# A change to a kernel

A Trainium2 kernel in raw Bass. Each change is traced through the code before it is run; then its result is given, and at the end why.

## The inputs

From the reference program:

~~~python
D_MODEL = 1024
BATCH = 1
SEQ = 256
DEPTH = 2
MLSTM_INNER = 2 * D_MODEL
MLSTM_HEADS = 4
MLSTM_HEAD_DIM = MLSTM_INNER // MLSTM_HEADS
MLSTM_CONV = 4
QKV_BLOCK = 4
MLSTM_CHUNK = 128
S5_GROUP = 16
S5_GROUPS = D_MODEL // S5_GROUP
S5_STATE = 64
S5_CHUNK = 128
DT_MIN = 0.001
DT_MAX = 0.1
D_FF = 2816
N_EXPERTS = 8
TOP_K = 2
N_EVEN = (DEPTH + 1) // 2
N_ODD = DEPTH // 2
DEEPNORM_ALPHA = (2 * DEPTH) ** 0.25
DEEPNORM_BETA = (8 * DEPTH) ** -0.25
LN_EPS = 1e-5
GRID_W = 64
CTX_LEN = 256
N_MIXERS = 3
EPS = 1e-6
ROPE_BASE = 10000.0
Q_BLOCK = 128
N_MOD = 6
MLA_HEADS = 8
MLA_NOPE = 128
MLA_ROPE = 64
MLA_V = 128
MLA_Q_RANK = 384
MLA_KV_RANK = 256
HG_HEADS = 8
HG_DK = D_MODEL // HG_HEADS
HG_DV = D_MODEL // HG_HEADS
HG_CHUNK = 64
DF_HEADS = 8
DF_DQK = D_MODEL // (2 * DF_HEADS)
DF_DV = 2 * DF_DQK
D_FF_2 = -(-(8 * D_MODEL) // (3 * 256)) * 256
N_MLA = (DEPTH + N_MIXERS - 1) // N_MIXERS
N_HG = (DEPTH + N_MIXERS - 2) // N_MIXERS
N_DF = DEPTH // N_MIXERS
def setup_inputs(seed=0):
    out = dict(first_inputs(seed))
    for name, value in second_inputs(seed + 1).items():
        if name != "x":
            out[name + "_2"] = value
    return out
def setup_inputs(seed=0):
    import zlib
    import numpy as np
    out = dict(_drawn_inputs(seed))
    spreads = {}
    factors = {'ada_b': 3.279,
     'ln_mix_g': 2.729,
     'ln_mix_b': 2.83,
     'ln_ffn_g': 2.924,
     'ln_ffn_b': 2.824,
     'mlstm_conv_b': 6.962,
     'mlstm_norm_w': 8.0,
     'mlstm_skip': 8.0,
     's5_lambda_re': 64.0,
     's5_lambda_im': 40.512,
     's5_b_re': 64.0,
     's5_b_im': 64.0,
     's5_c_re': 46.016,
     's5_c_im': 64.0,
     's5_log_dt': 55.424,
     's5_b_glu': 6.132,
     'norm1_w_2': 7.053,
     'norm2_w_2': 6.452,
     'mla_q_norm_w_2': 8.0,
     'mla_kv_norm_w_2': 8.0,
     'mla_qn_w_2': 8.0,
     'mla_qr_w_2': 8.0,
     'mla_kn_w_2': 8.0,
     'mla_kr_w_2': 8.0,
     'hg_o_norm_w_2': 27.082}
    for name, (base, spread) in spreads.items():
        noise = np.random.default_rng([zlib.crc32(name.encode()), seed]).standard_normal(out[name].shape)
        drawn = base * np.exp(spread * noise) if base else spread * noise
        out[name] = jnp.asarray(drawn.astype(out[name].dtype))
    for name, factor in factors.items():
        out[name] = (out[name] * factor).astype(out[name].dtype)
    return out
~~~

## The kernel

This version passes the check below. Parts that the changes do not touch are left out, as marked.

~~~python
from contextlib import ExitStack
import numpy as np
import concourse.bass as bass
from concourse import mybir
P = 128
F32 = mybir.dt.float32
ALU = mybir.AluOpType
ACT = mybir.ActivationFunctionType
AX = mybir.AxisListType
D = 1024
T = 256
DC = D // P
# ... lines 13 to 15 left out
DI = 2 * D
IC = DI // P
NH = 4
DH = DI // NH
HC = DH // P
# ... lines 21 to 34 left out
RING = 6
SLOT = 2048
NB = 4
BANK = 512
LEVELS = [64, 32, 16, 8, 4, 2, 1]
ADA_STAGES = {"a": (0, 6), "b": (6, 18), "c": (24, 24)}
def shape_constants():
    p = np.arange(P)
    parts = {}
    def put(name, a):
        full = np.zeros((P, a.shape[1]), np.float32)
        full[: a.shape[0]] = a
        parts[name] = full
    put("ident", np.eye(P))
    put("ones", np.ones((P, P)))
    put("block4", (p[:, None] // 4 == np.arange(32)[None]).astype(np.float32))
# ... lines 51 to 56 stand in the diff
    rows = T // 64
    row = np.repeat(np.arange(rows, dtype=np.float32), 64)
    col = np.tile(np.arange(64, dtype=np.float32), rows)
    inv = np.power(np.float32(10000.0), -np.arange(0, 32, 2, dtype=np.float32) / np.float32(32)).astype(np.float32)
    ar, ac = row[:, None] * inv, col[:, None] * inv
# ... lines 62 to 75 left out
    masks.append(np.eye(P, dtype=bool))
    put("levels", np.concatenate(masks, 1).astype(np.float32))
    put("earlier", (p[:, None] < p[None]).astype(np.float32))
    put("slots", np.tile(p[None], (P, 1)))
# ... lines 80 to 92 left out
    order = [("gate", 0), ("up", 0)]
# ... lines 94 to 127 left out
ATTN_SEQ = attention_sequence()
TILES = [("ada_a", 12), ("m_in", 16), ("ada_b", 36), ("m_out", 8), ("ffn0", 3 * FSTEPS), ("ada_c", 48), ("glu", 8),
# ... lines 130 to 137 stand in the diff
        ("moe", 2 * FSTEPS * NE), ("ln3", 2), ("ctxT", 4), ("rms0", 1),
        ("mla_seq", len(MLA_SEQ)), ("rope", AH + 1), ("attn", len(ATTN_SEQ)), ("mla_o", 8), ("rms1", 1),
# ... lines 140 to 142 left out
def build_program(nc, w, const, out):
    _, cols = shape_constants()
    tile_of, job_of = reserve(TILES), reserve(JOBS)
    with ExitStack() as ctx:
        signals = {}
        def S(name):
            if name not in signals:
                signals[name] = ctx.enter_context(nc.semaphore(name))
            return signals[name]
        def sb(name, shape, scope=ctx):
            return scope.enter_context(nc.sbuf_tensor(name, shape, F32))
        loaded = [S(f"slot_loaded{i}") for i in range(RING)]
        tile_begun = S("tile_begun")
        bank_full = [S(f"bank_full{i}") for i in range(NB)]
        bank_out = [S(f"bank_out{i}") for i in range(NB)]
        psum = ctx.enter_context(nc.psum_tensor("psum", [P, 8, BANK], F32))
        ring = sb("ring", [P, RING, SLOT])
        cst = sb("cst", [P, const.shape[1] - 2 * P])
        prow = sb("prow", [P, 5, P])
        par = sb("par", [P, 5 * P])
        xT = sb("xT", [P, DC, T])
# ... lines 164 to 167 left out
        stat = sb("stat", [P, 2, T])
        zeros = sb("zeros", [P, P])
        router_w = sb("router_w", [P, DC, NE])
        one = sb("one", [P, 3])
        ln_eps, rms_eps = one[:, 1:2], one[:, 2:3]
        def c_(name):
            a, b = cols[name]
            return cst[:, a:b]
        ident, ones = c_("ident"), c_("ones")
# ... lines 177 to 180 left out
        def wait_tile(pe, t, it=None, per=0):
            pe.wait_ge(loaded[t % RING], val(16 * (t // RING + 1), it, 16 * (per // RING)))
        def wait_free(pe, j, it=None, per=0):
            if it is not None or j // NB > 0:
                pe.wait_ge(bank_out[j % NB], val(j // NB, it, per // NB))
        def wait_full(eng, j, it=None, per=0):
            eng.wait_ge(bank_full[j % NB], val(j // NB + 1, it, per // NB))
        def full(ins, j):
            ins.then_inc(bank_full[j % NB], 1)
        def out_of(ins, j):
            ins.then_inc(bank_out[j % NB], 1)
        def wait_out(eng, j, it=None, per=0):
            eng.wait_ge(bank_out[j % NB], val(j // NB + 1, it, per // NB))
        def bank(j):
            return psum[:, j % NB, :]
# ... lines 196 to 248 left out
        def col(name, k=0, n=1):
            a = prow_at[name] + k
            return par[:, a:a + n]
        act_in = sb("act_in", [P, DC, T])
        first = ctx.enter_context(ExitStack())
        xm = sb("xm", [P, IC, T + 4], first)
        zs = sb("zs", [P, IC, T], first)
        work = ExitStack()
        xc = sb("xc", [P, IC, T], work)
        qk = sb("qk", [P, IC, 2, T], work)
        vbuf = sb("vbuf", [P, 2, DI], work)
        bd = sb("bd", [P, 3, IC, P], work)
        qkv_small = sb("qkv_small", [P, 3, IC, 4], work)
        wgates = sb("wgates", [P, 3 * IC, 2 * NH], work)
# ... lines 263 to 270 stand in the diff
        nm = bd[:, 0].rearrange("p c o -> p (c o)").rearrange("p (h k t) -> p h k t", h=NH, k=2)
# ... lines 272 to 277 stand in the diff
        hid = zs[:, 0:4].rearrange("p (b a) t -> p b a t", a=2)
        sil = zs[:, 4:8].rearrange("p (b a) t -> p b a t", a=2)
# ... lines 280 to 379 left out
        def _(sp):
            def load(t, width, shape, src, it=None, per=0):
                if it is not None or t >= RING:
                    sp.wait_ge(tile_begun, val(t - RING + 2, it, per))
# ... lines 384 to 386 left out
                sp.dma_start(dst, src).then_inc(loaded[t % RING], 16)
            def load_cols(t, mat, n0, n, k0=0, kc=DC, it=None, per=0):
                src = mat[k0 * P:(k0 + kc) * P].rearrange("(c p) n -> p c n", p=P)[:, :, bass.ds(n0, n)]
                load(t, kc * n, [("p (c n) -> p c n", dict(c=kc))], src, it, per)
# ... lines 391 to 415 left out
            def stage_prep():
                sp.dma_start(cst[:], const[:, 0:cst.shape[1]]).then_inc(S("params_in"), 16)
# ... lines 418 to 421 left out
                for i, name in enumerate(("mlstm_wq", "mlstm_wk", "mlstm_wv")):
                    src = w[name][0].rearrange("(c n) i o -> (n i) c o", n=32)
                    sp.dma_start(qkv_small[:, i], src).then_inc(S("mlstm_small_in"), 16)
                sp.dma_start(wgates[:], w["mlstm_w_gates"][0].rearrange("(c p) g -> p c g", p=P)
                             ).then_inc(S("mlstm_small_in"), 16)
            def stage_ada0():
                ada(tile_of["ada_a"], w["ada_w"][0], 0, 12)
            def stage_mlstm():
                t0 = tile_of["m_in"]
                for j in range(16):
                    load_cols(t0 + j, w["mlstm_w_in"][0], 256 * j, 256)
                ada(tile_of["ada_b"], w["ada_w"][0], 12 * 256, 12)
# ... lines 434 to 440 stand in the diff
            def stage_s5():
                sp.dma_start(order_[:], const[:, cst.shape[1]:].rearrange("p (i s) -> p i s", i=2)
# ... lines 443 to 445 left out
                t0, glu = tile_of["glu"], w["s5_w_glu"][0]
# ... lines 447 to 478 left out
            def stage_ffn2():
                t0 = tile_of["ffn2"]
# ... lines 481 to 485 left out
                for i in range(12):
                    k0 = 4 * (i % 6)
# ... lines 488 to 518 left out
        def _(pe):
            def mm_pair(t, j, src, kc=DC, start=True, stop_=True, it=None, per_t=0, per_j=0, width=256):
# ... lines 521 to 523 left out
                for n in range(2):
                    for k in range(kc):
# ... lines 526 to 528 left out
                        if n == 0 and k == 0:
                            last.then_inc(tile_begun, 1)
                full(last, j)
            def stats(j, src, n, width=T, rows=P):
                wait_free(pe, j)
                for k in range(n):
                    last = pe.matmul(bank(j)[0:rows, 0:width], ones[0:rows, 0:rows], src(k), start=k == 0, stop=k == n - 1)
                full(last, j)
# ... lines 537 to 543 left out
            def ada_columns(stage, s, n):
                pe.wait_ge(S("mod_rows_out"), ADA_STAGES[stage][0] + s + 1)
# ... lines 546 to 551 left out
            def ada_step(stage, s, who, n):
# ... lines 553 to 562 left out
                for k in range(DC):
# ... lines 564 to 567 left out
                    if k in (0, DC - 1):
                        last.then_inc(tile_begun, 1)
# ... lines 570 to 576 left out
            def ffn(name, steps, ready):
                hid = ffn_bufs[name][0]
                t0, j0 = tile_of[name], job_of[name]
# ... lines 580 to 585 left out
                def down(t, i, it, last_step=False):
                    wait_tile(pe, t, it, 6)
                    wait_out(pe, j0 + 2 * i + 1, it, 4)
                    for n in range(DC):
                        for k in range(2):
                            last = pe.matmul(psum[:, NB + n // 2, (n % 2) * T:(n % 2 + 1) * T],
                                             ring[:, t % RING, k * D + n * P:k * D + (n + 1) * P],
                                             hid[:, i % 2, k], start=False, stop=last_step and k == 1,
                                             skip_group_check=True)
                            if n == 0 and k == 0:
                                last.then_inc(tile_begun, 1)
# ... lines 597 to 604 left out
            def stage_prep():
                pe.wait_ge(S("params_in"), 16 * (1 + len(prow_dmas)))
                for g in range(5):
                    turn(job_of["params"] + g, [prow[:, g, :]])
                pe.wait_ge(S("x_in"), 16)
                for g in range(4):
                    turn(job_of["xT"] + g, [xtok[:, a, (2 * g + d) * P:(2 * g + d + 1) * P]
                                            for d in range(2) for a in range(2)])
# ... lines 613 to 624 stand in the diff
                    wait_free(pe, j)
# ... lines 626 to 654 stand in the diff
                wait_free(pe, j)
                pe.wait_ge(S("gate_rows_ready"), 1)
                for a in range(2):
                    last = pe.matmul(bank(j)[:, a * NH:(a + 1) * NH], gate_rows[0:NH, 4, a * P:(a + 1) * P],
                                     ident[0:NH, 0:NH], start=True, stop=True)
                full(last, j)
                for h in range(NH):
                    j = job_of["m_rows"] + h
# ... lines 663 to 676 stand in the diff
                    for s in range(2):
                        for c in range(HC):
# ... lines 679 to 684 stand in the diff
                    wait_out(pe, job_of["m_v"] + 7)
                    for g in range(2):
                        wait_free(pe, j + 2 + g)
                        for e in range(2):
                            for s in range(2):
                                at = h * DH + (2 * g + e) * P
# ... lines 691 to 718 stand in the diff
                layer_norm(1)
            def stage_s5():
# ... lines 721 to 757 left out
            def stage_moe():
# ... lines 759 to 766 left out
                for g in range(4):
                    a, c0 = g // 2, 4 * (g % 2)
# ... lines 769 to 803 left out
                def experts(gathered):
                    t0, j0 = tile_of["moe"], job_of["moe"]
# ... lines 806 to 813 left out
                    def gate_or_up(t, j, u, it):
                        wait_tile(pe, t, it, per_t)
                        wait_free(pe, j, it, per_j)
                        for n in range(2):
                            for k in range(DC):
# ... lines 819 to 823 left out
                                if n == 0 and k == 0:
                                    last.then_inc(tile_begun, 1)
                        full(last, j)
                    def down(t, u, it):
# ... lines 828 to 830 left out
                        for k in range(2):
                            if gathered:
                                for n in range(2):
# ... lines 834 to 837 left out
                                    if n == 0 and k == 0:
                                        last.then_inc(tile_begun, 1)
                            else:
                                for n in range(DC):
# ... lines 842 to 844 left out
                                    if n == 0 and k == 0:
                                        last.then_inc(tile_begun, 1)
# ... lines 847 to 970 left out
            def stage_ffn2():
                rms2(1, [lambda k: rms_sq2[:, k, 0:T], lambda k: rms_sq2[:, k, T:T2]])
                pe.wait_ge(S("a2_ready"), 2)
                t0, j0 = tile_of["ffn2"], job_of["ffn2"]
# ... lines 975 to 988 left out
                for i in range(12):
                    t, k0 = t0 + 22 + i, 4 * (i % 6)
# ... lines 991 to 1004 left out
            def stage_hg():
# ... lines 1006 to 1014 left out
                for i in range(8):
# ... lines 1016 to 1019 left out
                    for a in range(2):
                        tok = (2 * (i % 2) + a) * P
                        for k in range(DC):
                            last = pe.matmul(bank(j)[:, a * T:(a + 1) * T], a2[:, k, tok:tok + P],
                                             ring[:, t % RING, k * 256:(k + 1) * 256], start=k == 0, stop=k == DC - 1)
                            if i % 2 == 0 and a == 0 and k == 0:
                                last.then_inc(tile_begun, 1)
# ... lines 1027 to 1050 left out
                for h in range(AH):
                    for d in range(2):
                        last = pe.matmul(o_at(h), state[:, d, h, T:T + P], ework[:, d, h], start=False, stop=False,
                                         skip_group_check=True)
# ... lines 1055 to 1115 left out
        def _(act):
            def root(j, dst, src, n, eps):
                wait_full(act, j)
                out_of(act.activation(dst, src, ACT.Sqrt, bias=eps[0:dst.shape[0]], scale=1.0 / n), j)
            def layer_norm(i):
                wait_out(act, job_of[f"ln{i}"])
                act.activation(sqr[:], res[:], ACT.Square).then_inc(S("ln_sq_ready"), 1)
                j = job_of[f"ln{i}"] + 1
                root(j, stat[:, 0], bank(j)[:, 0:T], D, ln_eps)
            def mod_rows_out(stage, s):
                act.wait_ge(tile_begun, tile_of[f"ada_{stage}"] + 2 * s + 2)
                act.activation(mod_rows, psum[:, 6, :], ACT.Copy).then_inc(S("mod_rows_out"), 1)
# ... lines 1128 to 1140 left out
            def stage_prep():
                wait_out(act, job_of["params"] + 4)
# ... lines 1143 to 1148 left out
            def stage_mlstm():
# ... lines 1150 to 1157 left out
                for c in range(IC):
                    act.wait_ge(S("conv_sum_ready"), c + 1)
                    act.activation(xc[:, c], xc[:, c], ACT.Silu, bias=col("mlstm_conv_b", c)).then_inc(S("conv_ready"), 1)
                    if c >= 2:
                        j = job_of["m_qk"] + c - 2
                        wait_full(act, j)
                        out_of(act.activation(qk[:, c - 2], bank(j).rearrange("p (a t) -> p a t", a=2), ACT.Copy), j)
                    if c % 2 and c >= 3:
                        mod_rows_out("b", c // 2 - 1)
                for c in range(IC - 2, IC):
                    j = job_of["m_qk"] + c
# ... lines 1169 to 1183 stand in the diff
                act.activation(gate_rows[0:NH, 6], gate_rows[0:NH, 6], ACT.Exp, scale=-1.0).then_inc(S("gate_rows_ready"), 1)
                for h in range(NH):
# ... lines 1186 to 1200 stand in the diff
                act.wait_ge(S("theta_ready"), 1)
                act.activation(sv[:, 3], sv[:, 3], ACT.Exp)
# ... lines 1203 to 1221 left out
            def stage_s5():
# ... lines 1223 to 1227 left out
                for i in range(4):
# ... lines 1229 to 1232 left out
                    for n in range(2):
                        last = act.activation(sil[:, i % 2, n], bank(j)[:, n * T:(n + 1) * T], ACT.Sigmoid,
                                              bias=col("s5_b_glu", DC + 2 * i + n))
                    out_of(last, j)
                layer_norm(2)
            def stage_moe():
# ... lines 1239 to 1254 left out
                def experts(gathered):
                    n_cols = SLOTS if gathered else T
                    def outputs(e, it):
                        act.wait_ge(S("hidden_free"), val(2 + FSTEPS * (e + 1), it, PAIR_STEPS))
                        act.activation(ye[:, 0:BANK], psum[:, NB, :], ACT.Copy)
                        act.activation(ye[:, BANK:D], psum[:, NB + 1, :], ACT.Copy).then_inc(S("ye_ready"), 1)
# ... lines 1261 to 1407 left out
        def _(dve):
# ... lines 1409 to 1413 left out
            def ada(count, l, c0, c1, at, n):
                dve.wait_ge(S("mods_full"), count)
                bias = col(f"ada_b{l}", c0, c1 - c0)[:, :, None].broadcast_to([P, c1 - c0, n])
# ... lines 1417 to 1453 left out
            def ffn_residual(m):
# ... lines 1455 to 1458 left out
                dve.scalar_tensor_tensor(res[:], xT[:], ALPHA, res[:], ALU.mult, ALU.add).then_inc(S("ln_sum_ready"), 1)
            def stage_prep():
# ... lines 1461 to 1466 left out
                for g in range(5):
                    j = job_of["params"] + g
                    wait_full(dve, j)
                    out_of(dve.tensor_copy(par[:, g * P:(g + 1) * P], bank(j)[:, 0:P]), j)
                for g in range(4):
# ... lines 1472 to 1477 stand in the diff
                    for c in range(IC):
# ... lines 1479 to 1484 stand in the diff
                modulate(0, 0, "mlstm_in_ready")
                for c in range(IC):
                    wait_out(dve, job_of["m_in"] + c // 2)
                    dve.tensor_scalar(xc[:, c], xm[:, c, 1:1 + T], col("conv_w", c), None, ALU.mult)
                    for k in range(1, CONV):
                        dve.drain()
# ... lines 1491 to 1507 stand in the diff
                dve.tensor_tensor_scan(g[0:NH, 3], g[0:NH, 7], g[0:NH, 1], 0.0, ALU.mult, ALU.add)
                dve.drain()
                dve.tensor_tensor(g[0:NH, 4], g[0:NH, 0], g[0:NH, 3], ALU.subtract)
                dve.drain()
                dve.tensor_tensor_scan(g[0:NH, 5], g[0:NH, 4], g[0:NH, 4], 0.0, ALU.max, ALU.max)
                dve.drain()
                dve.tensor_tensor(g[0:NH, 6], g[0:NH, 3], g[0:NH, 5], ALU.add)
                dve.tensor_scalar(g[0:NH, 5], g[0:NH, 5], -1.0, None, ALU.mult).then_inc(S("m_sum_ready"), 1)
                j = job_of["m_cT"]
                wait_full(dve, j)
                out_of(dve.tensor_copy(cT, bank(j)[:, 0:2 * NH].rearrange("p (s h) -> p s h", s=2)), j)
                wait_out(dve, job_of["m_qk"] + IC - 1)
                for h in range(NH):
# ... lines 1521 to 1540 stand in the diff
                    out_of(dve.scalar_tensor_tensor(recip_[:, 0], bank(j + 1)[:, 0:T], -1.0, recip_[:, 0],
                                                    ALU.mult, ALU.max), j + 1)
                    dve.drain()
                    dve.reciprocal(recip_[:, 1], recip_[:, 0])
                    dve.drain()
                    for g in range(2):
                        wait_full(dve, j + 2 + g)
# ... lines 1548 to 1574 stand in the diff
                    for n in range(2):
                        last = dve.tensor_scalar(res[:, 2 * g + n], bank(j)[:, n * T:(n + 1) * T],
                                                 mod1[:, 0, 16 + 2 * g + n, 0:1], None, ALU.mult)
                    out_of(last, j)
                dve.drain()
                dve.scalar_tensor_tensor(res[:], xT[:], ALPHA, res[:], ALU.mult, ALU.add).then_inc(S("ln_sum_ready"), 1)
# ... lines 1581 to 1629 left out
            def stage_s5():
# ... lines 1631 to 1643 left out
                def pair(c, i):
# ... lines 1645 to 1647 left out
                    dve.wait_ge(bank_full[j % NB], c + (j // NB + 1))
# ... lines 1649 to 1711 left out
                dve.scalar_tensor_tensor(res[:], xT[:], ALPHA, res[:], ALU.mult, ALU.add).then_inc(S("ln_sum_ready"), 1)
# ... lines 1713 to 1887 left out
            def stage_ffn2():
# ... lines 1889 to 1899 left out
                for half in range(2):
                    dve.wait_ge(S("ffn2_sum"), half + 1)
# ... lines 1902 to 1908 left out
            def stage_hg():
# ... lines 1910 to 1956 left out
                def att_out(n):
# ... lines 1958 to 1964 left out
                    else:
                        mask = c_("levels")[:, (lev - 1) * P:lev * P]
                        ins = dve.tensor_tensor(atts[n % 4], src, mask[:, None, :].broadcast_to([P, 4, P]), ALU.mult)
# ... lines 1968 to 2029 left out
        def _(pool):
            def bc(v, n):
                return v[:, :, None].broadcast_to([P, v.shape[1], n])
# ... lines 2033 to 2038 stand in the diff
            for i in range(2):
                step(bbar[:, i], bmat[:, i], bc(kr, SH), ALU.mult)
                step(btmp, bmat[:, 1 - i], bc(ki, SH), ALU.mult)
# ... lines 2042 to 2111 left out
def kernel(**inputs):
# ... lines 2113 to 2124 left out
    const = nc.dram_tensor("shape_constants", table.shape, F32, kind="ExternalInput").ap()
# ... lines 2126 to 2129 left out
~~~

## The check

Each version is built for the chip and then run in the instruction-level simulator with its race detector on. The run must end, and the outputs must be finite and agree with the reference within bounds. A version can fail by a data race, a semaphore race, a deadlock, NaN or inf, wrong values, a read of memory that it has not written, or a refusal by the build. The simulator fills memory that was never written with NaN and refuses most reads of bytes that still belong to an earlier tile. The race detector takes semaphore waits and drains, with what follows from them, as order. Queue order serves between TensorE's matmuls and transposes, except in the row-tile case below; on another engine it does not order a compute instruction's write after an earlier compute instruction's read, whatever the distance. It also counts as data races, when nothing orders them, two engines on one PSUM bank and 32-partition quadrant, reads included; two matmuls from different row tiles of one tiling mode into one bank and quadrant; and two Pool instructions in which different Q7 cores both read or both write the same 16 partitions, the cores being counted from each operand's start partition. A wait on an engine's compute instruction covers its earlier compute instructions. Most reads of SBUF or PSUM bytes last written under another tensor's name are refused, padding included.

## Change 1, to the kernel above

~~~diff
--- before.py
+++ after.py
@@ -51,6 +51,7 @@
     s = p[:, None, None] + P * np.arange(2)[None, :, None]
     put("causal", np.where(s <= np.arange(T)[None, None], 0.0, -1e30).reshape(P, 2 * T))
     put("partial", (p[:, None] % 32 == np.arange(2)[None]).astype(np.float32))
+    put("pick", (p[:, None] % 32 == np.arange(2 * NH)[None]).astype(np.float32))
     put("half", (p[:, None] // 64 == np.arange(2)[None]).astype(np.float32))
     put("parity", ((p[None] // SH) % 2 == p[:, None] // 64).astype(np.float32))
     put("before", np.tile((np.arange(NE)[None] < np.arange(NE)[:, None]).reshape(1, -1), (P, 1)))
@@ -130,8 +131,8 @@
          ("moe", 3 * FSTEPS * NE), ("mla_in", 3), ("mla_uq", 3), ("mla_ukv", 2), ("mla_o", 4),
          ("ffn2", 34), ("hg_z", 8), ("hg_q", 4), ("hg_i", 4), ("hg_g", 4), ("hg_o", 4),
          ("ffn3", 3 * FSTEPS)]
-JOBS = [("params", 5), ("xT", 4), ("m_in", 16), ("m_qk", 16), ("m_vT", 8), ("m_gates", 1),
-        ("m_fsel", 1), ("m_cT", 1), ("m_rows", NH), ("m_v", 8), ("m_head", 4 * NH), ("m_norm", 2 * NH),
+JOBS = [("params", 5), ("xT", 4), ("m_fold", 4), ("m_in", 16), ("m_qk", 16), ("m_fsel", 1),
+        ("m_v", 8), ("m_cT", 1), ("m_rows", NH), ("m_head", 4 * NH),
         ("m_out", 4), ("ln0", 2), ("ffn0", 2 * FSTEPS), ("ln1", 2), ("s_bT", 4), ("s_cT", 4),
         ("s_pair", NPAIR), ("glu", 8), ("ln2", 2), ("router", 1), ("u_tok", 4), ("gateT", 1),
         ("places", 1), ("gates", 4), ("scatterT", 4), ("gather", 16),
@@ -263,8 +264,10 @@
         work.close()
         order_ = sb("order", [P, 2, P], first)
         earlier, slots = order_[:, 0], order_[:, 1]
+        gate_w = order_.rearrange("p i s -> p (i s)").rearrange("p (k c g) -> p k c g", k=2, g=2 * NH)
+        gate_fold = act_in.rearrange("p c t -> p (c t)")[:, 0:12 * IC * NH].rearrange("p (k c g) -> p k c g", k=2, g=2 * NH)
+        lanes = act_in.rearrange("p c t -> p (c t)")[:, 4 * BANK - 4 * P:4 * BANK].rearrange("p (o m) -> p o m", o=4)
         mod_rows = stat.rearrange("p a t -> p (a t)")
-        vT = vbuf.rearrange("p a b -> p (a b)").rearrange("p (c t) -> p c t", t=T)
         xtok = zs.rearrange("p c t -> p (c t)")[:, 0:2 * D].rearrange("p (a d) -> p a d", a=2)
         hT = qk[:, :, 0, :]
         gate_rows = act_in
@@ -272,6 +275,9 @@
         decay = bd[:, 1, 0:4].rearrange("p c o -> p (c o)").rearrange("p (s t) -> p s t", s=2)
         scor = bd[:, 1, 4:12].rearrange("p c o -> p (c o)").rearrange("p (k s t) -> p k s t", k=2, s=2)
         recip_ = bd[:, 1, 12:16].rearrange("p c o -> p (c o)").rearrange("p (k t) -> p k t", k=2)
+        hsq = bd[:, 2, 0:8].rearrange("p c o -> p (c o)").rearrange("p (c t) -> p c t", t=T)
+        h_rstd = bd[:, 2, 8:12].rearrange("p c o -> p (c o)").rearrange("p (k t) -> p k t", k=2)
+        GATES, MEAN, VAR = NB, NB, NB + 1
         cT = small[:, 0:8].rearrange("p (s h) -> p s h", s=2)
         res = xm.rearrange("p c t -> p (c t)")[:, 0:DC * T].rearrange("p (c t) -> p c t", t=T)
         sqr = xm.rearrange("p c t -> p (c t)")[:, DC * T:2 * DC * T].rearrange("p (c t) -> p c t", t=T)
@@ -434,7 +440,7 @@
                 ada(tile_of["ada_b"] + 12, w["ada_w"][1], 0, 24)
                 t0 = tile_of["m_out"]
                 for j in range(8):
-                    load_cols(t0 + j, w["mlstm_w_out"][0], 256 * (j // 2), 256, k0=8 * (j % 2))
+                    load_cols(t0 + j, w["mlstm_w_out"][0], 256 * (j % 4), 256, k0=8 * (j // 4))
             def stage_ffn0():
                 w13 = w["ffn_w13"][0]
                 ffn(tile_of["ffn0"], w13[:, 0:FF], w13[:, FF:2 * FF], w["ffn_w2"][0])
@@ -613,12 +619,24 @@
             def stage_ada0():
                 for i in range(6):
                     ada_step("a", i, 0, 1)
+                    if i == 1:
+                        gate_weights()
                 ada_end("a", 1)
+            def gate_weights():
+                pe.wait_ge(S("lanes_ready"), 1)
+                pe.wait_ge(S("mlstm_small_in"), 64)
+                for o in range(4):
+                    j = job_of["m_fold"] + o
+                    wait_free(pe, j)
+                    full(pe.matmul(bank(j)[:, 0:6 * IC * NH], lanes[:, o], wgates.rearrange("p c g -> p (c g)"),
+                                   start=True, stop=True), j)
             def stage_mlstm():
                 pe.wait_ge(S("mlstm_in_ready"), 1)
                 for j in range(16):
                     mm_pair(tile_of["m_in"] + j, job_of["m_in"] + j, lambda k: act_in[:, k])
                 pe.wait_ge(S("block_diag_ready"), 3)
+                pe.wait_ge(S("gate_fold_ready"), 1)
+                pe.matmul(psum[:, GATES, 0:T], zeros[:], cst[:, 0:T], start=True, stop=False, skip_group_check=True)
                 for c in range(IC):
                     j = job_of["m_qk"] + c
                     pe.wait_ge(S("conv_ready"), c + 1)
@@ -626,29 +644,32 @@
                     for i in range(2):
                         last = pe.matmul(bank(j)[:, i * T:(i + 1) * T], bd[:, i, c], xc[:, c], start=True, stop=True)
                     full(last, j)
+                    if c % 4 == 3:
+                        for src, i in ((xc, 0), (xm, 2)):
+                            for k in range(c - 3, c + 1):
+                                g = 32 * (k % 4)
+                                last = pe.matmul(psum[g:g + 2 * NH, GATES, 0:T], gate_w[:, i // 2, k],
+                                                 src[:, k, 4 * (i // 2):4 * (i // 2) + T],
+                                                 start=False, stop=c == IC - 1 and i == 2, skip_group_check=True)
+                        if c == IC - 1:
+                            last.then_inc(S("gates_full"), 1)
                     if c % 2:
                         ada_step("b", c // 2, 0, 1)
-                for g in range(8):
-                    j = job_of["m_vT"] + g
-                    wait_free(pe, j)
-                    for i in range(2):
-                        last = pe.matmul(bank(j)[:, i * T:(i + 1) * T], bd[:, 2, 2 * g + i], xm[:, 2 * g + i, 4:4 + T],
-                                         start=True, stop=True)
-                    full(last, j)
-                j = job_of["m_gates"]
-                wait_free(pe, j)
-                wait_out(pe, job_of["m_qk"] + IC - 1)
-                wait_out(pe, job_of["m_vT"] + 7)
-                for i in range(3):
-                    for c in range(IC):
-                        src = vT[:, c] if i == 2 else qk[:, c, i]
-                        last = pe.matmul(bank(j)[0:8, 0:T], wgates[:, i * IC + c], src,
-                                         start=i == 0 and c == 0, stop=i == 2 and c == IC - 1)
-                full(last, j)
                 j = job_of["m_fsel"]
                 wait_free(pe, j)
-                wait_out(pe, job_of["m_gates"])
-                full(pe.matmul(bank(j)[0:NH, 0:T], ident[0:8, NH:2 * NH], gate_rows[0:8, 0], start=True, stop=True), j)
+                pe.wait_ge(S("gate_sums_ready"), 1)
+                for i in range(2):
+                    last = pe.matmul(bank(j)[0:NH, i * T:(i + 1) * T], c_("pick")[:, i * NH:(i + 1) * NH], gate_rows[:, 0],
+                                     start=True, stop=True)
+                full(last, j)
+                for g in range(8):
+                    a, c0 = g // 4, 4 * (g % 4)
+                    j = job_of["m_v"] + g
+                    wait_free(pe, j)
+                    for c in range(4):
+                        last = pe.matmul(bank(j)[:, c * P:(c + 1) * P], xm[:, c0 + c, 4 + a * P:4 + (a + 1) * P],
+                                         bd[:, 2, c0 + c], start=True, stop=True)
+                    full(last, j)
                 for i in range(2):
                     ada_step("b", 8 + i, 0, 1)
                 j = job_of["m_cT"]
@@ -663,14 +684,17 @@
                     wait_free(pe, j)
                     full(pe.matmul(bank(j), ident[0:NH, h:h + 1].broadcast_to([NH, P]),
                                    gate_rows[0:NH, 5:7].rearrange("p a t -> p (a t)"), start=True, stop=True), j)
-                for g in range(8):
-                    a, c0 = g // 4, 4 * (g % 4)
-                    j = job_of["m_v"] + g
-                    wait_free(pe, j)
-                    for c in range(4):
-                        last = pe.matmul(bank(j)[:, c * P:(c + 1) * P], xm[:, c0 + c, 4 + a * P:4 + (a + 1) * P],
-                                         bd[:, 2, c0 + c], start=True, stop=True)
-                    full(last, j)
+                def head_mean(h):
+                    wait_out(pe, job_of["m_head"] + 4 * h + 3)
+                    for k in range(HC):
+                        last = pe.matmul(psum[:, MEAN, 0:T], ones, hT[:, h * HC + k], start=k == 0, stop=k == HC - 1)
+                    last.then_inc(S("h_mean_full"), 1)
+                def head_var(h):
+                    pe.wait_ge(S("h_sq_ready"), h + 1)
+                    for k in range(HC):
+                        last = pe.matmul(psum[:, VAR, 0:T], ones, hsq[:, k], start=k == 0, stop=k == HC - 1)
+                    last.then_inc(S("h_var_full"), 1)
+                wait_out(pe, job_of["m_qk"] + IC - 1)
                 for h in range(NH):
                     j = job_of["m_head"] + 4 * h
                     wait_free(pe, j)
@@ -679,6 +703,8 @@
                             last = pe.matmul(bank(j)[:, s * T:(s + 1) * T], qk[:, h * HC + c, 1, s * P:(s + 1) * P],
                                              qk[:, h * HC + c, 0], start=c == 0, stop=c == HC - 1)
                     full(last, j)
+                    if h:
+                        head_mean(h - 1)
                     ada_step("b", 10 + 2 * h, 0, 1)
                     wait_out(pe, j)
                     stats(j + 1, lambda s: scor[:, h % 2, s], 2)
@@ -691,28 +717,30 @@
                                 last = pe.matmul(bank(j + 2 + g)[:, e * T:(e + 1) * T], vbuf[:, s, at:at + P],
                                                  scor[:, h % 2, s], start=s == 0, stop=s == 1)
                         full(last, j + 2 + g)
+                    if h:
+                        head_var(h - 1)
                     ada_step("b", 11 + 2 * h, 0, 1)
                 ada_end("b", 1)
-                for h in range(NH):
-                    j = job_of["m_norm"] + 2 * h
-                    wait_out(pe, job_of["m_head"] + 4 * h + 3)
-                    stats(j, lambda k: hT[:, h * HC + k], HC)
-                    pe.wait_ge(S("h_sq_ready"), h + 1)
-                    stats(j + 1, lambda k: vT[:, (h % 2) * HC + k], HC)
-                pe.wait_ge(S("h_out_ready"), 1)
-                for g in range(4):
-                    t, j = tile_of["m_out"] + 2 * g, job_of["m_out"] + g
-                    wait_tile(pe, t)
-                    wait_tile(pe, t + 1)
-                    wait_free(pe, j)
-                    for n in range(2):
-                        for k in range(IC):
-                            last = pe.matmul(bank(j)[:, n * T:(n + 1) * T],
-                                             ring[:, (t + k // 8) % RING, (k % 8) * 256 + n * P:(k % 8) * 256 + (n + 1) * P],
-                                             hT[:, k], start=k == 0, stop=k == IC - 1)
-                            if (n, k) in ((0, 0), (1, 8)):
-                                last.then_inc(tile_begun, 1)
-                    full(last, j)
+                head_mean(NH - 1)
+                for half in range(2):
+                    pe.wait_ge(S("h_out_ready"), 2 * half + 2)
+                    for g in range(4):
+                        t, j = tile_of["m_out"] + 4 * half + g, job_of["m_out"] + g
+                        wait_tile(pe, t)
+                        if half == 0:
+                            wait_free(pe, j)
+                        for n in range(2):
+                            for k in range(8):
+                                last = pe.matmul(bank(j)[:, n * T:(n + 1) * T],
+                                                 ring[:, t % RING, k * 256 + n * P:k * 256 + (n + 1) * P],
+                                                 hT[:, 8 * half + k], start=half == 0 and n == 0 and k == 0,
+                                                 stop=half == 1 and k == 7, skip_group_check=True)
+                                if n == 0 and k == 0:
+                                    last.then_inc(tile_begun, 1)
+                        if half == 1:
+                            full(last, j)
+                        elif g == 1:
+                            head_var(NH - 1)
                 layer_norm(0)
             def stage_ffn0():
                 ffn("ffn0", FSTEPS, lambda: pe.wait_ge(S("ffn0_in_ready"), 1))
@@ -1169,15 +1197,15 @@
                     wait_full(act, j)
                     out_of(act.activation(qk[:, c], bank(j).rearrange("p (a t) -> p a t", a=2), ACT.Copy), j)
                 mod_rows_out("b", 7)
-                for g in range(8):
-                    j = job_of["m_vT"] + g
-                    wait_full(act, j)
-                    out_of(act.activation(vT[:, 2 * g:2 * g + 2], bank(j).rearrange("p (a t) -> p a t", a=2), ACT.Copy), j)
                 wait_out(act, job_of["m_fsel"])
                 act.activation(gate_rows[0:NH, 2], gate_rows[0:NH, 2], ACT.Exp)
                 act.drain()
                 act.wait_ge(S("eps_ready"), 1)
                 act.activation(gate_rows[0:NH, 2], gate_rows[0:NH, 2], ACT.Ln, bias=one[0:NH, 0:1]).then_inc(S("ln_f_ready"), 1)
+                for g in range(4, 8):
+                    j = job_of["m_v"] + g
+                    wait_full(act, j)
+                    out_of(act.activation(vbuf[:, 1, (g - 4) * BANK:(g - 3) * BANK], bank(j), ACT.Copy), j)
                 for i in range(2):
                     mod_rows_out("b", 8 + i)
                 act.wait_ge(S("m_sum_ready"), 1)
@@ -1186,15 +1214,22 @@
                     for s in range(2):
                         act.wait_ge(S("decay_sum_ready"), 2 * h + s + 1)
                         act.activation(decay[:, s], decay[:, s], ACT.Exp, bias=cT[:, s, h:h + 1]).then_inc(S("decay_ready"), 1)
-                    for i in range(2):
-                        mod_rows_out("b", 10 + 2 * h + i)
-                for h in range(NH):
-                    wait_out(act, job_of["m_norm"] + 2 * h)
-                    act.activation(vT[:, (h % 2) * HC:(h % 2 + 1) * HC], hT[:, h * HC:(h + 1) * HC], ACT.Square
-                                   ).then_inc(S("h_sq_ready"), 1)
-                    j = job_of["m_norm"] + 2 * h + 1
-                    root(j, stat[:, h % 2], bank(j)[:, 0:T], DH, ln_eps)
+                    if h:
+                        head_squares(h - 1)
+                    mod_rows_out("b", 10 + 2 * h)
+                    if h:
+                        head_root(h - 1)
+                    mod_rows_out("b", 11 + 2 * h)
+                head_squares(NH - 1)
+                head_root(NH - 1)
                 layer_norm(0)
+            def head_squares(h):
+                act.wait_ge(S("h_centered"), h + 1)
+                act.activation(hsq, hT[:, h * HC:(h + 1) * HC], ACT.Square).then_inc(S("h_sq_ready"), 1)
+            def head_root(h):
+                act.wait_ge(S("h_var_full"), h + 1)
+                act.activation(h_rstd[:, h % 2], psum[:, VAR, 0:T], ACT.Sqrt, bias=ln_eps, scale=1.0 / DH
+                               ).then_inc(S("h_root_ready"), 1)
             def s5_exponentials():
                 act.wait_ge(S("s5_in"), 9 * 16)
                 act.activation(sv[:, 0], sv[:, 0], ACT.Exp).then_inc(S("dt_ready"), 1)
@@ -1472,6 +1507,10 @@
                     j = job_of["xT"] + g
                     wait_full(dve, j)
                     out_of(dve.tensor_copy(xT[:, 2 * g:2 * g + 2], bank(j).rearrange("p (a t) -> p a t", a=2)), j)
+                for o in range(4):
+                    last = dve.tensor_copy(lanes[:, o].rearrange("p (n i) -> p n i", i=4),
+                                           ident.rearrange("p (n o) -> p n o", o=4)[:, :, o:o + 1].broadcast_to([P, 32, 4]))
+                last.then_inc(S("lanes_ready"), 1)
                 dve.wait_ge(S("mlstm_small_in"), 64)
                 mask = c_("block4")[:, :, None].broadcast_to([P, 32, 4])
                 for i in range(3):
@@ -1479,6 +1518,19 @@
                         last = dve.tensor_tensor(bd[:, i, c].rearrange("p (n o) -> p n o", o=4),
                                                  qkv_small[:, i, c:c + 1].broadcast_to([P, 32, 4]), mask, ALU.mult)
                     last.then_inc(S("block_diag_ready"), 1)
+                qkv = qkv_small.rearrange("p i c o -> p (i c) o")
+                for o in range(4):
+                    j = job_of["m_fold"] + o
+                    wait_full(dve, j)
+                    out_of(dve.tensor_tensor(gate_fold[:, min(o, 1)],
+                                             bank(j)[:, 0:6 * IC * NH].rearrange("p (c g) -> p c g", g=2 * NH),
+                                             qkv[:, :, o:o + 1].broadcast_to([P, 3 * IC, 2 * NH]), ALU.mult), j)
+                    dve.drain()
+                    if o:
+                        dve.tensor_tensor(gate_fold[:, 0], gate_fold[:, 0], gate_fold[:, 1], ALU.add)
+                        dve.drain()
+                dve.tensor_tensor(gate_w[:, 0], gate_fold[:, 0, 0:IC], gate_fold[:, 0, IC:2 * IC], ALU.add)
+                dve.tensor_copy(gate_w[:, 1], gate_fold[:, 0, 2 * IC:3 * IC]).then_inc(S("gate_fold_ready"), 1)
             def stage_ada0():
                 ada(1, 0, 0, 24, 0, 1)
             def stage_mlstm():
@@ -1491,17 +1543,22 @@
                         last = dve.scalar_tensor_tensor(xc[:, c], xm[:, c, 1 + k:1 + k + T], col("conv_w", k * IC + c),
                                                         xc[:, c], ALU.mult, ALU.add)
                     last.then_inc(S("conv_sum_ready"), 1)
-                j = job_of["m_gates"]
-                wait_full(dve, j)
+                dve.wait_ge(S("gates_full"), 1)
                 g = gate_rows
-                out_of(dve.tensor_scalar(g[0:8, 0], bank(j)[0:8, 0:T], col("b_gates")[0:8], None, ALU.add), j)
+                dve.tensor_scalar(g[:, 0], psum[:, GATES, 0:T], col("b_gates"), None, ALU.add
+                                  ).then_inc(S("gate_sums_ready"), 1)
                 j = job_of["m_fsel"]
                 wait_full(dve, j)
-                f = bank(j)[0:NH, 0:T]
+                f = bank(j)[0:NH, T:2 * T]
+                dve.tensor_copy(g[0:NH, 0], bank(j)[0:NH, 0:T])
                 dve.tensor_scalar(g[0:NH, 1], f, 0.0, None, ALU.min)
                 dve.drain()
                 out_of(dve.scalar_tensor_tensor(g[0:NH, 2], g[0:NH, 1], 2.0, f, ALU.mult, ALU.subtract), j)
                 dve.memset(g[0:NH, 7], 1.0)
+                for v in range(4):
+                    j = job_of["m_v"] + v
+                    wait_full(dve, j)
+                    out_of(dve.tensor_copy(vbuf[:, 0, v * BANK:(v + 1) * BANK], bank(j)), j)
                 dve.wait_ge(S("ln_f_ready"), 1)
                 dve.tensor_tensor(g[0:NH, 1], g[0:NH, 1], g[0:NH, 2], ALU.subtract)
                 dve.drain()
@@ -1521,20 +1578,33 @@
                     j = job_of["m_rows"] + h
                     wait_full(dve, j)
                     out_of(dve.tensor_copy(nm[:, h], bank(j).rearrange("p (k t) -> p k t", k=2)), j)
-                for g in range(8):
-                    a, c0 = g // 4, 4 * (g % 4)
-                    j = job_of["m_v"] + g
-                    wait_full(dve, j)
-                    out_of(dve.tensor_copy(vbuf[:, a, c0 * P:(c0 + 4) * P], bank(j)), j)
                 causal = c_("causal").rearrange("p (s t) -> p s t", s=2)
-                for h in range(NH):
+                def decays(h):
                     for s in range(2):
                         dve.tensor_tensor(decay[:, s], nm[:, h, 0], causal[:, s], ALU.add).then_inc(S("decay_sum_ready"), 1)
+                def head_centre(h):
+                    dve.wait_ge(S("h_mean_full"), h + 1)
+                    hh = hT[:, h * HC:(h + 1) * HC]
+                    dve.scalar_tensor_tensor(hh, psum[:, MEAN:MEAN + 1, 0:T].broadcast_to([P, HC, T]), -1.0 / DH, hh,
+                                             ALU.mult, ALU.add).then_inc(S("h_centered"), 1)
+                def head_scale(h):
+                    hh, rstd = hT[:, h * HC:(h + 1) * HC], h_rstd[:, h % 2:h % 2 + 1]
+                    dve.wait_ge(S("h_root_ready"), h + 1)
+                    dve.reciprocal(rstd, rstd)
+                    dve.drain()
+                    dve.tensor_tensor(hh, hh, rstd.broadcast_to([P, HC, T]), ALU.mult)
+                    dve.wait_ge(S("skip_ready"), h + 1)
+                    dve.drain()
+                    dve.tensor_tensor(hh, hh, zs[:, h * HC:(h + 1) * HC], ALU.mult).then_inc(S("h_scaled"), 1)
+                decays(0)
+                for h in range(NH):
                     j = job_of["m_head"] + 4 * h
                     dve.wait_ge(S("decay_ready"), 2 * h + 2)
                     wait_full(dve, j)
                     out_of(dve.scalar_tensor_tensor(scor[:, h % 2], bank(j).rearrange("p (s t) -> p s t", s=2), DH ** -0.5,
                                                   decay[:], ALU.mult, ALU.mult), j)
+                    if h:
+                        head_centre(h - 1)
                     wait_full(dve, j + 1)
                     dve.tensor_tensor(recip_[:, 0], bank(j + 1)[:, 0:T], nm[:, h, 1], ALU.max)
                     dve.drain()
@@ -1548,27 +1618,14 @@
                         out_of(dve.tensor_tensor(hT[:, h * HC + 2 * g:h * HC + 2 * g + 2],
                                                bank(j + 2 + g).rearrange("p (a t) -> p a t", a=2),
                                                recip_[:, 1:2].broadcast_to([P, 2, T]), ALU.mult), j + 2 + g)
+                    if h + 1 < NH:
+                        decays(h + 1)
+                    if h:
+                        head_scale(h - 1)
+                head_centre(NH - 1)
                 ada(2, 0, 24, 48, 24, 1)
                 ada(2, 1, 0, 48, 48, 1)
-                for h in range(NH):
-                    j = job_of["m_norm"] + 2 * h
-                    wait_full(dve, j)
-                    hh = hT[:, h * HC:(h + 1) * HC]
-                    out_of(dve.scalar_tensor_tensor(hh, bank(j)[:, None, 0:T].broadcast_to([P, HC, T]), -1.0 / DH, hh,
-                                                  ALU.mult, ALU.add), j)
-                    wait_out(dve, j + 1)
-                    dve.reciprocal(stat[:, h % 2], stat[:, h % 2])
-                    dve.drain()
-                    dve.tensor_tensor(hh, hh, stat[:, h % 2:h % 2 + 1].broadcast_to([P, HC, T]), ALU.mult)
-                    dve.drain()
-                    for c in range(h * HC, (h + 1) * HC):
-                        dve.tensor_scalar(xc[:, c], xc[:, c], col("mlstm_skip", c), None, ALU.mult)
-                    dve.drain()
-                    for c in range(h * HC, (h + 1) * HC):
-                        dve.scalar_tensor_tensor(hT[:, c], hT[:, c], col("mlstm_norm_w", c), xc[:, c], ALU.mult, ALU.add)
-                    dve.drain()
-                    last = dve.tensor_tensor(hh, hh, zs[:, h * HC:(h + 1) * HC], ALU.mult)
-                last.then_inc(S("h_out_ready"), 1)
+                head_scale(NH - 1)
                 for g in range(4):
                     j = job_of["m_out"] + g
                     wait_full(dve, j)
@@ -2033,6 +2090,21 @@
             def step(*a):
                 pool.tensor_tensor(*a)
                 pool.drain()
+            pool.wait_ge(S("gates_full"), 1)
+            for h in range(NH):
+                for c in range(h * HC, (h + 1) * HC):
+                    pool.tensor_scalar(xc[:, c], xc[:, c], col("mlstm_skip", c), None, ALU.mult)
+                pool.drain()
+                hc = slice(h * HC, (h + 1) * HC)
+                pool.tensor_tensor(xc[:, hc], xc[:, hc], zs[:, hc], ALU.mult)
+                pool.drain()
+                for c in range(h * HC, (h + 1) * HC):
+                    last = pool.tensor_scalar(zs[:, c], zs[:, c], col("mlstm_norm_w", c), None, ALU.mult)
+                last.then_inc(S("skip_ready"), 1)
+            for h in range(NH):
+                hc = slice(h * HC, (h + 1) * HC)
+                pool.wait_ge(S("h_scaled"), h + 1)
+                pool.tensor_tensor(hT[:, hc], hT[:, hc], xc[:, hc], ALU.add).then_inc(S("h_out_ready"), 1)
             sn, kr, ki, cs = (sv[:, i] for i in (5, 10, 11, 12))
             pool.wait_ge(S("s5_params_ready"), 1)
             pool.wait_ge(S("s5_in"), 9 * 16)
~~~

### Trace

1. Hunks in order.
   - Constants: a new `pick` table, 8 columns of `cst`.
   - JOBS: `m_fold` 4 added; `m_vT`, `m_gates`, `m_norm` removed; `m_v` moved ahead of `m_cT`.
   - Views: `gate_w` on `order_`; `gate_fold` and `lanes` on `act_in`; `vT` removed; `hsq`, `h_rstd` on `bd[:, 2]`; GATES and MEAN in PSUM bank 4, VAR in bank 5.
   - SP: `m_out` tiles in k-half order.
   - PE: `gate_weights`, gate sums in column tiles, `m_v` earlier, `head_mean`/`head_var` inside the head loop, `m_out` in two halves.
   - ACT: half of the `vbuf` copies, `head_squares`, `head_root`.
   - DVE: lanes, fold, gate sums, centre and scale.
   - Pool: skip products on `xc` and `zs`, final add into `hT`.

2. Jobs. New bases: params 0, xT 5, m_fold 9, m_in 13, m_qk 29, m_fsel 45, m_v 46, m_cT 54, m_rows 55, m_head 59, m_out 75, ln0 79. PE issues them in that order: `gate_weights` sits in `stage_ada0` before `m_in`, and `m_v` follows `m_fsel`. Each printed job has one `full` and one `out_of`. Later stages shift from base 92 to 79; the printed formulas use `j % NB` and `j // NB`, which take any base. Lines that might need an aligned base are left out.

3. Fold shapes. `6 * IC * NH` is 384 columns, inside a 512-float bank. `gate_fold` is floats 0 to 767 of `act_in`, which gives (2, 48, 8). `lanes` is 1536 to 2047, which gives four matrices of 128. They do not overlap. Trip o=0 writes fold 0; o=1 writes fold 1, drains, adds into fold 0, drains; o=3 does the same. Does `modulate` overwrite `lanes` too early? DVE has met `wait_full` on all four fold jobs, so PE has read them. Could the wait for `m_fold` hang? PE needs two ada steps, `lanes_ready` and `mlstm_small_in` 64 (four DMAs of 16). DVE posts `lanes_ready` before it waits on the fold, so no printed cycle appears; the ada step's own waits are partly left out.

4. `gate_w`: 2·16·8 = 256 floats, exactly `order_` of [P, 2, P], 1024 bytes per partition. Where does `order_` lie? The allocation sequence is `xm` and `zs` in `first`, then `work = ExitStack()` with `xc`, `qk`, `vbuf`, `bd`, `qkv_small`, `wgates` in `work`, then `work.close()`, and only then `order_ = sb("order", [P, 2, P], first)`. These lines stand next to one another. Closing `work` returns its space, and the first tensor allocated afterwards takes the start of it. That start is `xc`, whose first chunk `xc[:, 0]` is 256 floats, the same 1024 bytes. In the old code this was harmless: `order_` was first written by the DMA in `stage_s5`, after the mLSTM stage had finished with `xc`.

5. Lifetimes of those bytes after the change. DVE in `stage_prep` writes `dve.tensor_tensor(gate_w[:, 0], ...)` and `dve.tensor_copy(gate_w[:, 1], ...)`, with `gate_fold_ready` on the last. In `stage_mlstm`, trip c=0, DVE runs `dve.tensor_scalar(xc[:, c], xm[:, c, 1:1 + T], ...)` and three more taps into `xc[:, 0]`. ACT then applies Silu to `xc[:, 0]` and posts `conv_ready` 1. PE first reads `gate_w` at c=3, after `pe.wait_ge(S("conv_ready"), c + 1)` with value 4. So the overwrite of `xc[:, 0]` always precedes the first gate matmul.

6. Is there a schedule on which PE reads `gate_w` beforehand? No: at c=3 the wait for `conv_ready` 4 covers ACT's earlier writes to `xc[:, 0]`, and the gate matmuls at c=7, 11 and 15 come later still. Nothing rewrites `order_` before then. The operand `gate_w[:, i // 2, k]` therefore covers bytes last written under the name `xc`. The check refuses such a read.

7. Would a race be reported on these bytes first? DVE's `gate_w` write and its later `xc[:, 0]` write are on one queue; between them lies `ada`, whose results `modulate` reads, so a drain belongs there though its line is left out. PE's read is ordered after the `xc` writes by `conv_ready`, and Pool's later write to `xc` waits `gates_full`. No unordered pair is seen.

8. Gate sums. The zero matmul opens bank 4 over 128 partitions; the later ones write 8 partitions at 0, 32, 64, 96 with `start=False`. By the Trainium skill's PSUM page, a matmul without `first_mm` adds where the bit is set, and the zero matmul sets all four quadrants. All contract over 128 rows, so they are column tiles, not row tiles. `pick` then sums p, p+32, p+64, p+96. `b_gates` is now added on every partition; this is sound only if its column is zero past row 7, and the fill of `prow` is left out. The earlier copies into `par` needed finite entries there.

9. Remaining head work. `head_mean(h)` waits on `m_head` + 4h+3, which DVE releases after `head_centre(h-1)`, so bank 4 is free. ACT writes `hsq` for h only after `head_root(h-1)` has met `h_var_full`. `head_var(h)` follows `h_sq_ready`, which ACT posts after reading VAR for h-1. These closures hold.

10. `m_out` halves. `start` is set only at half 0, n=0, k=0 in each bank. The n=1 columns find clear bits and overwrite, as the skill's PSUM page describes. Half 0 waits `h_out_ready` 2 and half 1 waits 4; Pool posts one per head. `head_var(3)` inside half 0 needs only `head_centre(3)`, already requested through `head_mean(3)`. Nothing stops here.

11. Weighing: the decisive finding is the reuse of `order_` before `xc` is written. It is met on every schedule, at the first gate matmul of c=3, before the head loop or the outputs. The misaligned later job bases and the bias fill are only possibilities in unseen lines. The forecast is a refused read of bytes that now hold another tensor's data.

Verdict before the run: it reads memory that it has not written, or goes out of bounds (chance of passing: 7 in 100).

### Result

The version read memory that it had not written, or went out of bounds.

~~~text
RuntimeError: Attempt to read data for sbuf tensor order (id: 28) accessed memory that's potentially conflicting with
  - xc (line 154, 
~~~

## Trying a fix

Steps 4 to 6 found this fault: the refused tensor `order` (id 28) is `gate_w` on `order_`, and the cut message names `xc` as conflicting. The repair needs 256 floats outside the tensors alive in the stage. `wgates` has 384, dead after the folds. A drain before `decays(0)` replaces order lost with the `m_v` move.

~~~diff
--- before.py
+++ after.py
@@ -265,5 +265,5 @@
         order_ = sb("order", [P, 2, P], first)
         earlier, slots = order_[:, 0], order_[:, 1]
-        gate_w = order_.rearrange("p i s -> p (i s)").rearrange("p (k c g) -> p k c g", k=2, g=2 * NH)
+        gate_w = wgates[:, 0:2 * IC].rearrange("p (k c) g -> p k c g", k=2)
         gate_fold = act_in.rearrange("p c t -> p (c t)")[:, 0:12 * IC * NH].rearrange("p (k c g) -> p k c g", k=2, g=2 * NH)
         lanes = act_in.rearrange("p c t -> p (c t)")[:, 4 * BANK - 4 * P:4 * BANK].rearrange("p (o m) -> p o m", o=4)
@@ -1597,4 +1597,5 @@
                     dve.drain()
                     dve.tensor_tensor(hh, hh, zs[:, h * HC:(h + 1) * HC], ALU.mult).then_inc(S("h_scaled"), 1)
+                dve.drain()
                 decays(0)
                 for h in range(NH):
~~~

DVE writes `gate_w` after `wait_full` on all four `m_fold` jobs, so PE has finished with `wgates`, and PE reads it back after `gate_fold_ready`. No space is added, and the old kernel kept `wgates` alive longer. The drain orders the `nm` copies before `decays(0)`. The remaining risk lies in later code that this stop hid: the fill of `b_gates` past row 7, and left-out waits on renumbered jobs or on `h_out_ready`. A pass is somewhat likelier than not. Chance of passing: 64 in 100.

The patched version passed the check.

The pass confirms that `wgates` is a safe home for `gate_w` in the simulator, and that the doubts about `b_gates`, job numbers and `h_out_ready` do not fail the check; the patched version was not run on a chip. The patch cures the refused read and gives up no part of the change. The drain before `decays(0)` answers an order that the printed lines lack, but no run tested it alone.

## Why change 1 failed

The deciding rule is the check's: most reads of SBUF or PSUM bytes last written under another tensor's name are refused, as this one was. On a chip the gates would be wrong: by the code's addresses the matmuls would take convolution outputs as gate weights.

The drain answers a separate point that no message reports: only a wait or a drain counts as order between an engine's write and its later read. Before the change DVE's waits on the `m_v` jobs, which followed `m_rows`, stood between.

The trace in hindsight. Steps 4 to 6 decided it, and they hold. Step 7 rested on a left-out `ada` line for the order between DVE's two writes; the result does not contradict it. The patched version's pass settles step 8's doubt about the `b_gates` fill and step 11's about shifted job bases, for the simulator. Step 8 asks too much of `b_gates`: `pick` takes only rows with `p % 32` below 8, so the column must be zero on rows 32 to 39, 64 to 71 and 96 to 103, and merely finite on the rest past row 7. Step 9 missed that, in the printed lines, nothing orders the read of `nm[:, 0, 0]` in `decays(0)` after the `m_rows` copies.

To carry over. When a change gives a new, earlier use to a tensor allocated after a scope closes, work out which closed tensor's bytes it lies on, and whether either of the two is written between a write of the other and the read of it.
